# A change to a kernel

A Trainium2 kernel in raw Bass. Each change is traced through the code before it is run; then its result is given, and at the end why.

## The inputs

From the reference program:

~~~python
D_MODEL = 1024
BATCH = 1
SEQ = 1024
DEPTH = 1
DEC_BATCH = 8
DEC_SEQ = 1
PAST_LEN = 8192
PAGE_SIZE = 128
EPS = 1e-6
POOL_GROUPS = 4
POOL_IN = D_MODEL // 2
POOL_GC = POOL_IN // POOL_GROUPS
POOL_OUT_GC = D_MODEL // POOL_GROUPS
POOL_WINDOWS = (2, 4, 8, 16)
POOL_HIST = max(POOL_WINDOWS) - 1
RET_HEADS = 4
RET_DK = D_MODEL // 8
RET_DV = D_MODEL // RET_HEADS
RET_CHUNK = 128
ROPE_BASE = 10000.0
N_GROUPS = 4
EXPERTS_PER_GROUP = 8
N_EXPERTS = N_GROUPS * EXPERTS_PER_GROUP
TOP_K_EXPERT = 2
D_EXPERT = D_MODEL // 4
MOE_BLOCK = 128
QK_W = RET_HEADS * RET_DK
V_W = RET_HEADS * RET_DV
IN_SPLITS = (POOL_IN, POOL_IN + QK_W, POOL_IN + 2 * QK_W, POOL_IN + 2 * QK_W + V_W, POOL_IN + 2 * QK_W + V_W + D_MODEL)
IN_WIDTH = POOL_IN + 2 * QK_W + V_W + 2 * D_MODEL
kernel_name = 'hybrid_pool_retention_hmoe_step'
_drawn_inputs = setup_inputs
def setup_inputs(seed: int = 0) -> dict:
    key = jax.random.key(seed)
    ks = jax.random.split(key, 18)
    def nrm(k, shape, scale):
        return jax.random.normal(k, shape, jnp.float32) * scale
    return {
        'x_prompt': nrm(ks[0], (BATCH, SEQ, D_MODEL), 1.0),
        'x_sample': nrm(ks[1], (DEC_BATCH, DEC_SEQ, D_MODEL), 1.0),
        'state_pool': nrm(ks[2], (DEPTH, DEC_BATCH, POOL_HIST, POOL_IN), 1.0),
        'state_ret': nrm(ks[3], (DEPTH, DEC_BATCH, RET_HEADS, RET_DK, RET_DV), 0.5),
        'g_mix': 1.0 + nrm(ks[4], (DEPTH, D_MODEL), 0.05),
        'w_in': nrm(ks[5], (DEPTH, D_MODEL, IN_WIDTH), D_MODEL ** -0.5),
        'w_pool': nrm(ks[6], (DEPTH, POOL_GROUPS, POOL_GC, POOL_OUT_GC), POOL_GC ** -0.5),
        'pool_scale': 1.0 + nrm(ks[7], (DEPTH, D_MODEL), 0.1),
        'ret_gn': 1.0 + nrm(ks[8], (DEPTH, D_MODEL), 0.05),
        'w_out': nrm(ks[9], (DEPTH, D_MODEL, D_MODEL), D_MODEL ** -0.5),
        'g_ffn': 1.0 + nrm(ks[10], (DEPTH, D_MODEL), 0.05),
        'w_grp': nrm(ks[11], (DEPTH, D_MODEL, N_GROUPS), D_MODEL ** -0.5),
        'w_exp': nrm(ks[12], (DEPTH, D_MODEL, N_GROUPS, EXPERTS_PER_GROUP), D_MODEL ** -0.5),
        'w1': nrm(ks[13], (DEPTH, N_EXPERTS, D_MODEL, D_EXPERT), D_MODEL ** -0.5),
        'w3': nrm(ks[14], (DEPTH, N_EXPERTS, D_MODEL, D_EXPERT), D_MODEL ** -0.5),
        'w2': nrm(ks[15], (DEPTH, N_EXPERTS, D_EXPERT, D_MODEL), D_EXPERT ** -0.5),
        'g_final': 1.0 + nrm(ks[16], (D_MODEL,), 0.05),
    }
def setup_inputs(seed=0):
    import zlib
    import numpy as np
    out = dict(_drawn_inputs(seed))
    spreads = {}
    factors = {}
    for name, (base, spread) in spreads.items():
        noise = np.random.default_rng([zlib.crc32(name.encode()), seed]).standard_normal(out[name].shape)
        drawn = base * np.exp(spread * noise) if base else spread * noise
        out[name] = __import__('jax').numpy.asarray(drawn.astype(out[name].dtype))
    for name, factor in factors.items():
        out[name] = (out[name] * factor).astype(out[name].dtype)
    return out
~~~

## The kernel

This version passes the check below. Parts that the changes do not touch are left out, as marked.

~~~python
from contextlib import ExitStack
import numpy as np
import concourse.bass as bass
from concourse import mybir
F32 = mybir.dt.float32
F32R = mybir.dt.float32r
BF16 = mybir.dt.bfloat16
I32 = mybir.dt.int32
ALU = mybir.AluOpType
ACT = mybir.ActivationFunctionType
AX = mybir.AxisListType.X
P = 128
D = 1024
KT = D // P
SEQ, NB, NTOK = 1024, 8, 1032
NT = 9
CH = SEQ // P
TC = NTOK // 3
H = 4
DV = 256
EPS = 1e-6
HIST = 15
SPAN = HIST + SEQ + 16 * NB
LAST = NTOK - P
Q3 = 96
NE, EPG, FE = 32, 8, 256
SPILL = 16
NBLK = NE + SPILL
SLOTS = 3
MAGIC = float(0x5F3759DF)
PAST = 8192
HCW = 2 * P + 16 + 8
def shape_constants():
    half = P // 2
# ... lines 35 to 37 left out
    cs = np.zeros((P, 2, NTOK), np.float32)
# ... lines 39 to 43 left out
    scale = P ** -0.5
    hc = np.zeros((P, H, HCW), np.float32)
# ... lines 46 to 79 left out
KMASK = QMASK + NB * 32
MISC = KMASK + NB
class Region:
    def __init__(self, nc, start, size):
        self.nc, self.at, self.end, self.where = nc, start, start + size, {}
    def place(self, name, shape, dtype):
        t = self.nc.alloc_sbuf_tensor_at(name, list(shape), dtype, offset=self.at)
        self.where[name] = self.at
        self.at += -(-int(np.prod(shape[1:])) * 4 // 32) * 32
        assert self.at <= self.end, (name, self.at - self.end)
        return t
class Steps:
    def __init__(self, eng, sem, carrier=None):
        self.eng, self.sem, self.carrier, self.base, self.n = eng, sem, carrier, 0, 0
    def do(self, ins):
        ins.then_inc(self.sem, 1)
        self.n += 1
        self.eng.wait_ge(self.sem, self.base + self.n)
        if self.carrier is not None:
            self.eng.sem_inc(self.carrier, 1)
    def round_(self, start, index, per):
        self.base, self.n = start + index * per, 0
def newton_rsqrt(steps, eng, x, y, half, t, rounds=3):
    steps.do(eng.tensor_scalar(half, x, -0.5, None, ALU.mult))
    for r in range(rounds):
        steps.do(eng.tensor_tensor(t, y, y, ALU.mult))
        steps.do(eng.tensor_tensor(t, t, half, ALU.mult))
        steps.do(eng.tensor_scalar(t, t, 1.5, None, ALU.add))
        last = eng.tensor_tensor(y, y, t, ALU.mult)
        if r < rounds - 1:
# ... lines 110 to 115 stand in the diff
def step_kernel(nc, x_prompt, x_sample, state_pool, state_ret, g_mix, w_in, w_pool, pool_scale, ret_gn,
                w_out, g_ffn, w_grp, w_exp, w1, w3, w2, g_final, c_cs, c_hc, c_misc,
                y_prompt, y_sample, pool_p, ret_p, pool_s, ret_s):
    w_in = w_in[0].rearrange("(k p) n -> p k n", p=P)
    w_out = w_out[0].rearrange("(k p) n -> p k n", p=P)
    x_p = x_prompt[0]
    x_s = x_sample.rearrange("b o d -> (b o) d")
    mixed_d = nc.dram_tensor("mixed_d", [NTOK, D], F32).ap()
    h2_d = nc.dram_tensor("h2_d", [NTOK, D], F32).ap()
    part_d = nc.dram_tensor("part_d", [2 * NTOK, D], F32).ap()
    with ExitStack() as ctx:
        def sem(name):
            return ctx.enter_context(nc.semaphore(name))
        banks = [ctx.enter_context(nc.psum_tensor(f"bank{i}", [P, 512], F32)) for i in range(8)]
# ... lines 130 to 133 left out
        misc = whole.place("misc", [P, MISC], F32)
        small = whole.place("small", [P, 96], F32)
        bits = whole.place("bits", [P, 32], I32)
        at_hT = whole.at
        hT = [whole.place(n, [P, KT, NTOK], F32R) for n in ("hT_hi", "hT_lo")]
        at_W = whole.at
        wuqk = [whole.place(n, [P, 3, KT, P], F32R) for n in ("wuqk_hi", "wuqk_lo")]
        at_vg = whole.at
        wvg = [whole.place(n, [P, 3, KT, DV], F32R) for n in ("wvg_hi", "wvg_lo")]
        raw = [whole.place(f"raw{i}", [P, 512], F32) for i in range(3)]
# ... lines 144 to 151 stand in the diff
        gn_b = rb.place("gn_b", [P, D], F32)
        line = [rb.place(f"line{i}", [P, SPAN + 1], F32) for i in range(3)]
        qT = rb.place("qT", [P, NTOK], F32)
        kT = rb.place("kT", [P, NTOK], F32)
# ... lines 156 to 172 left out
        hist = nc.alloc_sbuf_tensor_at("hist", [P, P], F32, offset=rb.where["scm1"])
# ... lines 174 to 197 left out
        rc.at = max(rc.at, at_small + 4 * (3 * D + 2 * D + 4 * D + 4 * FE + 5 * FE))
# ... lines 199 to 224 left out
        xg = [rx.place(f"xg{i}", [P, D], F32) for i in range(SLOTS)]
        yb = [rx.place(f"y{i}", [P, D], F32) for i in range(2)]
# ... lines 227 to 231 left out
        assert rx.at <= rc.where["vec"], (rx.at, rc.where["vec"])
        rf = Region(nc, at_W, 2 * 3 * KT * (P + DV) * 4)
        NPART, NZ = 5, 4
        parts = [rf.place(f"parts{i}", [P, 2, D], F32) for i in range(NPART)]
        zt = [rf.place(f"z{i}", [P, D], F32) for i in range(NZ)]
        gfin_b = rf.place("gfin_b", [P, D], F32)
# ... lines 238 to 244 stand in the diff
            return hc[:, bass.ds(h, 1), a:a + n].rearrange("p a b -> p (a b)")
        def head_col(j):
            return small[:, NOW + j:NOW + j + 1]
        const_in = [sem("const_in_a"), sem("const_in_b")]
        x_in = [sem(f"x_in{t}") for t in range(NT)]
        raw_in = [sem(f"raw_in{i}") for i in range(3)]
        misc_in = sem("misc_in")
# ... lines 252 to 262 left out
        part_out = [sem(f"part_out{i}") for i in range(SLOTS)]
        part_in = [sem(f"part_in{i}") for i in range(NPART)]
        gfin_in = sem("gfin_in")
# ... lines 266 to 272 stand in the diff
            "sq_done", "h_hi", "w_hi", "u_ev", "hist_ev", "ut_ev", "kz_ev", "v_ev", "sig_done",
            "m_hi", "sq2_done", "h2a_ev", "exp_done", "up_hi", "down_hi", "xT_hi_ev", "sig2_done", "aT_hi_ev",
# ... lines 275 to 281 stand in the diff
            "rstd3_done", "y2_done")}
        by_pool = {n: sem(n) for n in (
            "rms_ready", "sgn_done", "sum_done", "gathered_init", "icol_done", "jcol_done",
            "parts_ready", "y_done")}
        by_sp = {n: sem(n) for n in ("head_stored",)}
        S = {**by_pe, **by_act, **by_dve, **by_pool, **by_sp}
        steps_dve, steps_f, steps_pool = sem("steps_dve"), sem("steps_f"), sem("steps_pool")
        carrier = {n: sem(f"carry_{n}") for n in ("pool", "sp", "dve")}
        def begin(eng, own):
            for s in own.values():
                eng.sem_inc(s, 1)
        def after(n):
            return max(n, 0) + 1 if isinstance(n, int) else n + 1
        def carried(eng, who):
            eng.sem_inc(carrier[who], 1)
# ... lines 297 to 305 left out
        def load_piece(eng, q, h, n):
            eng.wait_ge(S["w_lo"], after(n - 2))
            src, _, (k, w) = piece(q, h)
            eng.dma_start(raw[q % 3][:, :].rearrange("p (k n) -> p k n", k=k), src).then_inc(raw_in[q % 3], 16)
# ... lines 310 to 371 left out
        def down_piece(s, j):
            at = (slice(None), j % 2, slice(j // 2 * 512, (j // 2 + 1) * 512))
# ... lines 374 to 423 left out
        def stage_c_sp(sp):
# ... lines 425 to 471 left out
            for n, t in enumerate(ORDER):
                dst = y_prompt[0, t * P:(t + 1) * P, :] if t < CH else y_sample.rearrange("b o d -> (b o) d")
# ... lines 474 to 480 left out
        def stage_c_act(act):
# ... lines 482 to 494 left out
            def step(t, s):
# ... lines 496 to 502 left out
                act.activation(junk_c[:, :], row_tile(x2, t), ACT.Square,
                               accum_out=small[:, SS + s:SS + s + 1]).then_inc(S["sq2_done"], 1)
# ... lines 505 to 549 left out
            def step_m(b, s, g):
                last = isinstance(b, int) and b == NE - 1
# ... lines 552 to 588 left out
            for n in range(NT):
# ... lines 590 to 594 left out
                for u in {3: (0, 1, 2), 6: (3, 4, 5), 8: (6,)}.get(n, ()):
                    act.wait_ge(S["rstd3_done"], after(u // 3 + 1))
                    y_stored_before(act, u)
                    act.activation(zt[u % NZ][rows_of(u), :], x2[rows_of(u), ORDER[u], :], ACT.Identity,
                                   scale=small[rows_of(u), RS + u:RS + u + 1]).then_inc(S["z_done"], 1)
        def three(pe, out, lhs, rhs, first, last):
            pe.matmul(out, lhs[0], rhs[0], start=first, stop=False)
            pe.matmul(out, lhs[0], rhs[1], start=False, stop=False)
            return pe.matmul(out, lhs[1], rhs[0], start=False, stop=last)
        def stage_c_pe(pe, last_samples):
            pe.wait_ge(S["sig_done"], after(9 * H))
            def mixed_over(t, s):
                for b in range(2):
# ... lines 608 to 610 left out
                    for j in range(4):
                        mm = pe.transpose(banks[b][:, j * P:(j + 1) * P], mi[s][:, (4 * b + j) * P:(4 * b + j + 1) * P],
                                          ident)
                    mm.then_inc(S["ct_mm"], 1)
            def out_product(t, s, ks=range(KT)):
# ... lines 616 to 618 left out
                for k in ks:
                    if is_first(t, 1):
                        pe.wait_ge(S["w_lo"], after(WOUT0 + (2 * k + 2 if k < 3 else 4 + k)))
                    for xi, wi in ((0, 0), (0, 1), (1, 0)):
                        for n in range(2):
                            mm = pe.matmul(banks[4 - 2 * s + n][:, :], mT[s][xi][:, k, :],
# ... lines 625 to 628 left out
            def h2_over(t, s):
                pe.wait_ge(S["h2_done"], after(t + 1))
                for b in range(2):
                    pe.wait_ge(S["lg_done" if b == 0 else "h2b_ev"], after(t))
                    for j in range(4):
                        k = 4 * b + j
                        mm = pe.transpose(banks[6 + b][:, j * P:(j + 1) * P], h2[s][:, k * P:(k + 1) * P], ident)
                    mm.then_inc(S["t2_mm"], 1)
            def router(t, s):
# ... lines 638 to 641 left out
                for k in range(KT):
                    mm = pe.matmul(banks[6][:, 0:36], h2T[s][:, k, :], wr[:, k, :], start=(k == 0),
# ... lines 644 to 677 left out
            for i in range(2 * NT):
                mm = pe.matmul(banks[2][:, 0:3 * NBLK], slot_hot[:, i, :], planes[:, i, :], start=(i == 0),
                               stop=(i == 2 * NT - 1))
            mm.then_inc(S["list_mm"], 1)
            def x_over(b, slot, used):
                pe.wait_ge(xg_in[slot], 16 * used)
                view = xg[slot][:, :].rearrange("p (d k) -> p k d", k=KT)
                for n in range(2):
                    pe.wait_ge(S["xT_lo_ev"], after(2 * (b - 1) + n + 1))
                    for j in range(4):
                        mm = pe.transpose(banks[n][:, j * P:(j + 1) * P], view[:, 4 * n + j, :], ident)
                    mm.then_inc(S["xt2_mm"], 1)
            def up(b, slot, s2):
                pe.wait_ge(S["a_done"], after(b - 1))
                out = banks[2 + s2][:, :].rearrange("p (j f) -> p j f", j=2)
                for k in range(KT):
# ... lines 694 to 697 left out
                    mm = three(pe, out, [t[:, k, :] for t in xT[s2]], [hi, lo], k == 0, k == KT - 1)
                    mm.then_inc(S["up_used"], 1)
            def a_over(b, s2):
# ... lines 701 to 703 left out
                for i in range(2):
                    mm = pe.transpose(banks[4][:, i * P:(i + 1) * P], view[:, i, :], ident)
                mm.then_inc(S["at_mm"], 1)
            def down(b, slot, s2):
                pe.wait_ge(S["aT_lo_ev"], after(b + 1))
                pe.wait_ge(S["y_ev"], after(2 * b))
                for j in range(4):
                    pe.wait_ge(S["down_lo"], after(4 * b + j + 1))
                    _, hi, lo = down_piece(slot, j)
                    mm = three(pe, banks[5 + j // 2][:, :], [t[:, j % 2, :] for t in aT[s2]], [hi, lo], j % 2 == 0,
# ... lines 714 to 732 left out
        def low_mixed(dve, t, s):
            for b in range(2):
                dve.wait_ge(S["m_hi"], after(2 * t + b + 1))
                at = (slice(None), slice(4 * b, 4 * b + 4), slice(None))
# ... lines 737 to 739 left out
        def stage_c_dve(dve, done):
# ... lines 741 to 750 left out
            def step(t, s, start, index):
# ... lines 752 to 759 left out
                dst = row_tile(x2, t)
                for n in range(2):
                    half = slice(n * 512, (n + 1) * 512)
# ... lines 763 to 766 left out
                ms, rs = small[:, MS + s:MS + s + 1], small[:, RS + s:RS + s + 1]
# ... lines 768 to 818 left out
            def step_m(b, s, g):
                last = isinstance(b, int) and b == NE - 1
# ... lines 821 to 853 left out
            def norms(i):
                a, b = 3 * i, 3 * i + 3
                dve.wait_ge(S["sq3_done"], after(b))
                ms, rs = small[:, MS + a:MS + b], small[:, RS + a:RS + b]
# ... lines 858 to 971 left out
        def stage_c_pool(pool):
# ... lines 973 to 1001 left out
            def scatter(b, slot, used, s2):
# ... lines 1003 to 1010 left out
                pool.indirect_dma_start(
                    out=part_d, out_offset=bass.IndirectOffsetOnAxis(ap=jcol[slot][:, :], axis=0),
                    in_=yb[s2][:, :], in_offset=None,
                    bounds_check=2 * NTOK - 1, oob_is_err=False).then_inc(part_out[slot], 16)
# ... lines 1015 to 1023 left out
            def more(b, i):
                pool.wait_ge(S["xt2_mm"], after(2 * b))
                carried(pool, "pool")
# ... lines 1027 to 1029 left out
                carried(pool, "pool")
# ... lines 1031 to 1034 left out
                r = rows_of(n)
                pool.wait_ge(S["z_done"], after(n + 1))
                pool.tensor_tensor(zt[n % NZ][r, :], zt[n % NZ][r, :], gfin_b[r, :], ALU.mult)\
                    .then_inc(S["y_done"], 1)
# ... lines 1039 to 1059 stand in the diff
            def store_states(h, g):
                sp.wait_ge(S["s_upd"], after(4 * h + g + 1))
                carried(sp, "sp")
                sp.dma_start(states(ret_s, h, g), sst[g % 2][:, :, :]).then_inc(ss_out[g % 2], 16)
            def load_states(h, g):
                if g >= 2:
                    sp.wait_ge(S["so_mm"], after(4 * h + g - 1))
                    carried(sp, "sp")
                    sp.wait_ge(ss_out[g % 2], 32 * h + 16)
                    carried(sp, "sp")
# ... lines 1070 to 1085 left out
            def head(h, first, last):
# ... lines 1087 to 1100 left out
                sp.dma_start(ps_b[:, :], pool_scale[0:1, bass.ds(h * DV, DV)].to_broadcast([P, DV]))\
                    .then_inc(misc_in, 16)
# ... lines 1103 to 1111 left out
                if not first:
                    sp.wait_ge(S["so_mm"], after(4 * h))
# ... lines 1114 to 1117 left out
                carried(sp, "sp")
                sp.dma_start(pool_p[0, 0, :, bass.ds(h * P, P)], uout[P - HIST:P, 0, :]).then_inc(u_out, 16)
                sp.dma_start(pool_s[0, :, HIST - 1:HIST, bass.ds(h * P, P)].rearrange("b a c -> (b a) c"),
                             uout[15:P:16, 1, :]).then_inc(u_out, 16)
                sp.wait_ge(S["state_new"], after(8 * h + 8))
                carried(sp, "sp")
# ... lines 1124 to 1127 left out
                head(h, False, False)
            head(H - 1, False, True)
            tail(H - 1, lambda i: first_loads_c(sp, i))
            sp.wait_ge(fixed_out, 16)
# ... lines 1132 to 1137 stand in the diff
        @block.scalar
# ... lines 1139 to 1176 stand in the diff
                    bank = banks[n % 2]
                    if n < 2:
                        act.activation(line[0][:, HIST + n * TC:HIST + (n + 1) * TC], bank[:, 0:TC], ACT.Copy)\
                            .then_inc(S["u_ev"], 1)
                    else:
# ... lines 1182 to 1188 stand in the diff
                act.activation(tail[:, :, 0:HIST], banks[4][:, 0:NB * HIST].rearrange("p (b s) -> p b s", b=NB),
                               ACT.Copy).then_inc(S["hist_ev"], 1)
                act.wait_ge(S["ut_mm"], after(h + 1))
                act.wait_ge(S["head_stored"], after(h))
                act.activation(uout[:, :, :], banks[5][:, 0:2 * P].rearrange("p (a n) -> p a n", a=2), ACT.Copy)\
                    .then_inc(S["ut_ev"], 1)
                act.wait_ge(S["now_ready"], after(h + 1))
                for c in range(NT):
                    lo = 0 if c < CH else Q3
                    act.wait_ge(S["kt_mm"], after(9 * h + c + 1))
                    if c == 0:
                        act.wait_ge(S["kblk_done"], after(h))
                    else:
                        act.wait_ge(S["kv_mm"], after(8 * h + c - 1))
                    act.activation(kz[c % 2][lo:P, :], banks[4][lo:P, 0:P], ACT.Copy if c == CH else ACT.Identity,
                                   scale=P ** -0.5 if c == CH else head_col(0)).then_inc(S["kz_ev"], 1)
                    if 1 <= c <= 6:
                        if c == 1:
                            act.wait_ge(S["uqk_mm"], after(9 * h + 9))
# ... lines 1208 to 1211 left out
                    act.wait_ge(S["v_mm"], after(9 * h + c + 1))
                    if c < 2:
                        act.wait_ge(S["so_mm"], after(4 * h))
                    else:
                        act.wait_ge(S["kv_mm"], after(8 * h + c - 1))
                    act.activation(vb[c % 2][:, :], banks[2 + c % 2][:, 0:DV], ACT.Copy).then_inc(S["v_ev"], 1)
# ... lines 1218 to 1222 left out
                head(h, False, False)
            head(H - 1, False, True)
            stage_c_act(act)
        @block.tensor
# ... lines 1227 to 1241 stand in the diff
                    pe.wait_ge(S["s_upd"], after(4 * h + g - 1))
                    for i in range(2):
                        mm = pe.matmul(banks[2 + g % 2][:, i * DV:(i + 1) * DV], kblk[Q3:P, 2 * g + i, :],
                                       vb[0][Q3:P, :], start=True, stop=True)
                    mm.then_inc(S["skv_mm"], 1)
                def read(g):
                    pe.wait_ge(S["s_upd"], after(4 * h + g + 1))
                    for i in range(2):
                        b = 2 * g + i
                        mm = pe.matmul(banks[6][Q3:P, 0:DV], qm[:, b, :], sst[g % 2][:, i, :],
                                       start=(b == 0), stop=(b == NB - 1))
                    mm.then_inc(S["so_mm"], 1)
                if n == 0:
                    pe.wait_ge(S["kblk_done"], after(h + 1))
                    pe.wait_ge(S["v_ev"], after(9 * h + 9))
                    pe.wait_ge(S["qm_done"], after(h + 1))
                    grow(0)
                    grow(1)
                elif n <= 4:
                    if n == 1:
                        pe.wait_ge(S["o_used"], after(9 * h + 8))
                        pe.matmul(banks[6][Q3:P, DV:2 * DV], ps32[:, :], wp[:, :], start=True, stop=True)
# ... lines 1264 to 1278 stand in the diff
                        pe.wait_ge(S["u_ev"], after(3 * h + n - 1))
                    else:
                        pe.wait_ge(S["qk_ev"], after(6 * h + n - 4))
                    if tc == 0:
                        pe.wait_ge(S["w_lo"], after(18 * h + 2 * (j + 1)))
                    out = banks[n % 2][:, 0:TC]
                    for k in range(KT):
                        mm = three(pe, out, [w[:, j, k, :] for w in wuqk],
                                   [x[:, k, tc * TC:(tc + 1) * TC] for x in hT], k == 0, k == KT - 1)
                    mm.then_inc(S["uqk_mm"], 1)
                    if n == 5:
                        pe.wait_ge(misc_in, 48 * h + 48)
                        pe.wait_ge(S["kz_ev"], after(9 * h))
                        pe.transpose(banks[4][:, 0:NB * HIST], hist[0:NB * HIST, :],
                                     ident[0:NB * HIST, 0:NB * HIST]).then_inc(S["ht_mm"], 1)
                pe.wait_ge(S["hist_ev"], after(h + 1))
                pe.wait_ge(S["u_ev"], after(3 * h + 3))
                pe.wait_ge(S["scm_done"], after(8 * h))
                pe.transpose(banks[5][:, 0:P], line[0][:, HIST + SEQ - P:HIST + SEQ], ident)
                pe.transpose(banks[5][:, P:2 * P], line[0][:, HIST + SEQ:SPAN], ident).then_inc(S["ut_mm"], 1)
                def before(c):
                    pe.wait_ge(S["kz_ev"], after(9 * h + c))
                    at = c * P if c < CH else LAST
                    pe.transpose(banks[4][:, 0:P], kT[:, at:at + P], ident).then_inc(S["kt_mm"], 1)
                    if c == CH:
                        return
                    if c == 0:
                        pe.wait_ge(S["ut_ev"], after(h + 1))
                        pe.wait_ge(S["qk_ev"], after(6 * h + 6))
                    pe.wait_ge(S["scm_done"], after(8 * h + c))
                    pe.matmul(banks[5][:, 0:P], kT[:, at:at + P], qT[:, at:at + P], start=True, stop=True)\
                        .then_inc(S["sc_mm"], 1)
                def project(c):
# ... lines 1312 to 1319 left out
                    at = c * P if c < CH else LAST
                    gates, v = banks[(9 + c) % 2], banks[2 + c % 2]
                    gates = gates[:, :].rearrange("p (a n) -> p a n", a=2)
                    for k in range(KT):
                        x = [t[:, k, at:at + P] for t in hT]
                        for xi, wi in ((0, 0), (0, 1), (1, 0)):
                            first, last = k == 0 and xi + wi == 0, k == KT - 1 and xi == 1
# ... lines 1327 to 1330 left out
                def attend(c):
# ... lines 1332 to 1339 left out
                    if c > 0:
                        pe.wait_ge(S["qx_done"], after(7 * h + c))
                        pe.wait_ge(S["state_new"], after(8 * h + c))
                        o = pe.matmul(banks[6][:, 0:DV], qx[s][:, :], state[:, :], start=False, stop=True)
                    o.then_inc(S["o_mm"], 1)
                    pe.wait_ge(S["kz_ev"], after(9 * h + c + 1))
                    pe.wait_ge(S["state_new"], after(8 * h + c))
                    pe.matmul(banks[7][:, 0:DV], kz[s][:, :], vb[s][:, :], start=True, stop=True)\
                        .then_inc(S["kv_mm"], 1)
# ... lines 1349 to 1359 left out
            stage_c_pe(pe, lambda n: attend_samples(H - 1, n))
        def low_piece(dve, q):
            _, (hi, lo), (k, w) = piece(q, 0)
            dve.tensor_tensor(lo, raw[q % 3][:, :].rearrange("p (k n) -> p k n", k=k), hi, ALU.subtract)\
                .then_inc(S["w_lo"], 1)
        @block.vector
        def _(dve):
            begin(dve, by_dve)
            steps = Steps(dve, steps_dve)
            steps.do(dve.memset(line[0][:, 0:HIST], 0.0))
# ... lines 1370 to 1420 stand in the diff
                s = c % 2
                if c < CH:
                    dve.wait_ge(S["o_mm"], after(8 * h + c + 1))
                else:
                    dve.wait_ge(S["so_mm"], after(4 * h + 4))
# ... lines 1426 to 1430 left out
                steps.do(dve.bn_stats(small[r, STAT:STAT + 6], o))
                carried(dve, "dve")
                steps.do(dve.bn_aggr(small[r, MEAN:MEAN + 2], small[r, STAT:STAT + 6]))
                steps.do(dve.tensor_scalar(small[r, VAR:VAR + 1], small[r, VAR:VAR + 1], EPS, None, ALU.add))
                steps.do(rsqrt_guess(steps, dve, small[r, VAR:VAR + 1], small[r, GUESS:GUESS + 1], bits[r, 9:10]))
            def finish_rest(h, c):
# ... lines 1437 to 1439 left out
                newton_rsqrt(steps, dve, small[r, VAR:VAR + 1], small[r, GUESS:GUESS + 1], small[r, HALF:HALF + 1],
                             small[r, TMP:TMP + 1]).then_inc(S["rstd_done"], 1)
                dve.wait_ge(S["rstd_done"], after(9 * h + c + 1))
                dve.tensor_scalar(onorm[r, :], o, small[r, MEAN:MEAN + 1], small[r, GUESS:GUESS + 1],
                                  ALU.subtract, ALU.mult).then_inc(S["o_used"], 1)
# ... lines 1445 to 1447 left out
            def tail(h, between):
                n = steps.n
                for g in range(4):
                    dve.wait_ge(S["skv_mm"], after(4 * h + g + 1))
                    dve.wait_ge(ss_in[g % 2], 32 * h + 16 * (g // 2) + 16)
                    dve.scalar_tensor_tensor(
                        out=sst[g % 2][:, :, :], in0=sst[g % 2][:, :, :], scalar=head_col(2),
                        in1=banks[2 + g % 2][:, :].rearrange("p (a n) -> p a n", a=2), op0=ALU.mult, op1=ALU.add)\
# ... lines 1456 to 1459 left out
            def head(h, first, last):
                steps.round_(before_heads - per_tail, h, per_head)
                if first:
                    steps.n = per_tail
                else:
                    def lows(g):
                        for q in range(6 + 3 * g, 9 + 3 * g):
                            dve.wait_ge(S["w_hi"], after(18 * h + q + 1))
                            low_piece(dve, q)
                    tail(h - 1, lows)
                dve.wait_ge(S["kz_ev"], after(9 * h))
# ... lines 1471 to 1490 stand in the diff
                    dve.wait_ge(S["sc_mm"], after(8 * h + c + 1))
                    if c > 1:
                        dve.wait_ge(S["o_mm"], after(8 * h + c - 1))
                    dve.tensor_tensor(scm[c % 2][:, :], banks[5][:, 0:P], head_tab(h, 0, P), ALU.mult)\
                        .then_inc(S["scm_done"], 1)
                    if c > 0:
                        dve.tensor_tensor(qx[c % 2][:, :], qT[:, c * P:(c + 1) * P], head_tab(h, P, P), ALU.mult)\
                            .then_inc(S["qx_done"], 1)
                def pool_means():
                    dve.wait_ge(S["u_ev"], after(3 * h + 3))
                    dve.wait_ge(S["hist_ev"], after(h + 1))
                    u, a, b = line[0], line[1], line[2]
                    steps.do(dve.tensor_tensor(a[:, 1:SPAN], u[:, 1:SPAN], u[:, 0:SPAN - 1], ALU.add))
                    for level, (src, dst, lo, gap) in enumerate(((a, b, 3, 2), (b, a, 7, 4), (a, b, 15, 8))):
# ... lines 1505 to 1512 left out
                    dve.tensor_copy(ps32[:, 24:32], a[:, HIST + SEQ + HIST:SPAN:16]).then_inc(S["pool_ready"], 1)
                def grow_state(c):
                    dve.wait_ge(S["kv_mm"], after(8 * h + c + 1))
# ... lines 1516 to 1556 left out
            tail(H - 1, lows)
            finish_rest(H - 1, CH)
            stage_c_dve(dve, before_heads + H * per_head)
        @block.gpsimd
# ... lines 1561 to 1570 stand in the diff
                        s = c % 2
                        pool.wait_ge(S["sig_done"], after(9 * h + c + 1))
                        carried(pool, "pool")
                        pool.tensor_tensor(sgn[s], sgn[s], gn_b[:, bass.ds(h * DV, DV)],
# ... lines 1575 to 1580 left out
                    carried(pool, "pool")
                    if c1 >= 2:
                        pool.wait_ge(mix_out[s], 16 * ((5 - s) * h + (c1 - 2) // 2 + 1))
                        carried(pool, "pool")
                    pool.tensor_tensor(mixed[s][:, :], onorm[:, :], pgate[:, :], ALU.add).then_inc(S["sum_done"], 1)
                    pool.wait_ge(S["sum_done"], after(9 * h + c1 + 1))
                    carried(pool, "pool")
                    if c1 < CH:
                        dst, src = mixed_d[c1 * P:(c1 + 1) * P, bass.ds(h * DV, DV)], mixed[s][:, :]
                    else:
                        dst, src = mixed_d[SEQ:NTOK, bass.ds(h * DV, DV)], mixed[s][120:P, :]
                    pool.dma_start(dst, src).then_inc(mix_out[s], 16)
# ... lines 1593 to 1619 left out
~~~

## The check

Each version is built for the chip and then run in the instruction-level simulator with its race detector on. The run must end, and the outputs must be finite and agree with the reference within bounds. A version can fail by a data race, a semaphore race, a deadlock, NaN or inf, wrong values, a read of memory that it has not written, or a refusal by the build. The simulator fills memory that was never written with NaN and refuses most reads of bytes that still belong to an earlier tile.

## Change 1, to the kernel above

~~~diff
--- before.py
+++ after.py
@@ -110,6 +110,17 @@
             steps.do(last)
     return last
 NEWTON = 12
+def rsqrt_columns(steps, eng, mean, v, half, y, t, rounds=3):
+    eng.tensor_scalar(half, mean, -0.5, -0.5 * EPS, ALU.mult, ALU.add)
+    steps.do(eng.tensor_scalar(v, mean, EPS, None, ALU.add))
+    steps.do(eng.tensor_scalar(y.bitcast(I32), v.bitcast(I32), -0.5, MAGIC, ALU.mult, ALU.add))
+    for r in range(rounds):
+        steps.do(eng.tensor_tensor(t, y, half, ALU.mult))
+        steps.do(eng.tensor_tensor(t, t, y, ALU.mult))
+        last = eng.scalar_tensor_tensor(out=y, in0=t, scalar=1.5, in1=y, op0=ALU.add, op1=ALU.mult)
+        if r < rounds - 1:
+            steps.do(last)
+    return last
 def rsqrt_guess(steps, eng, x, y, shifted):
     steps.do(eng.tensor_scalar(shifted, x.bitcast(I32), 1, None, ALU.logical_shift_right))
     return eng.tensor_scalar(y.bitcast(I32), shifted, -1.0, MAGIC, ALU.mult, ALU.add)
@@ -144,8 +155,8 @@
         at_small = whole.at
         ra = Region(nc, at_vg, 2 * 3 * KT * DV * 4)
         xall = ra.place("xall", [P, NT, D], F32)
-        gmix_b = ra.place("gmix_b", [P, D], F32)
         junk_a = ra.place("junk_a", [P, D], F32)
+        gmix = ra.place("gmix", [P, P], F32)
         rb = Region(nc, at_small, whole.end - at_small)
         cs = rb.place("cs", [P, 2, NTOK], F32)
         hc = rb.place("hc", [P, H, HCW], F32)
@@ -238,7 +249,13 @@
         junk_f = rf.place("junk_f", [P, D], F32)
         SS, MS, RS = 0, 9, 18
         HX, TX = 27, 36
-        STAT, MEAN, VAR, GUESS, HALF, TMP, NOW = 48, 54, 55, 56, 57, 58, 60
+        STAT, MEAN, VAR, GUESS, HALF, TMP, NOW, GCOL = 48, 54, 55, 56, 57, 58, 60, 72
+        GROUP = 3 * P
+        FIRST = [(j, tc) for tc in range(3) for j in range(3)]
+        def group_cols(g):
+            return slice(g * GROUP, min((g + 1) * GROUP, NTOK))
+        def turned(g, k):
+            return banks[2 + (KT * g + k) % 6]
         ident = misc[:, IDENT:IDENT + P]
         HC0 = 2 * P + 16
         def head_tab(h, a, n):
@@ -266,7 +283,7 @@
         y_out = [sem(f"y_out{i}") for i in range(NZ)]
         mix_out = [sem(f"mixed_out{i}") for i in range(2)]
         by_pe = {n: sem(n) for n in (
-            "xt_mm", "uqk_mm", "g_mm", "v_mm", "kt_mm", "sc_mm", "o_mm", "kv_mm", "skv_mm", "so_mm",
+            "xt_mm", "g_col_mm", "uqk_mm", "g_mm", "v_mm", "kt_mm", "sc_mm", "o_mm", "kv_mm", "skv_mm", "so_mm",
             "ht_mm", "ut_mm", "ct_mm", "w_mm", "t2_mm", "l_mm", "count_mm", "list_mm", "xt2_mm",
             "at_mm", "up_used", "down_used")}
         by_act = {n: sem(n) for n in (
@@ -275,7 +292,7 @@
             "y_ev", "sq3_done",
             "z_done")}
         by_dve = {n: sem(n) for n in (
-            "zeroed", "rms_guessed", "normed", "now_ready", "h_lo", "w_lo", "qk_ev", "wp_ready", "pool_ready", "scm_done", "qx_done",
+            "zeroed", "normed", "g_col", "now_ready", "h_lo", "w_lo", "qk_ev", "wp_ready", "pool_ready", "scm_done", "qx_done",
             "state_new", "rstd_done", "o_used", "on_ready", "pg_ready", "kblk_done", "qm_done", "s_upd",
             "m_lo", "x2_done", "h2_done", "h2b_ev", "lg_done", "exp_ready", "chosen_done",
             "hot_done", "routed", "up_lo", "down_lo", "xT_lo_ev", "a_done", "aT_lo_ev", "x3_done",
@@ -1039,21 +1056,29 @@
         @block.sync
         def _(sp):
             begin(sp, by_sp)
-            for t in range(NT):
-                rows = P if t < CH else NB
-                src = x_p[t * P:(t + 1) * P, :] if t < CH else x_s
-                sp.dma_start(xall[0:rows, t, :], src).then_inc(x_in[t], 16)
-                if t == 2:
-                    sp.dma_start(gmix_b[:, :], g_mix[0:1, :].to_broadcast([P, D])).then_inc(const_in[0], 16)
-                    sp.dma_start(misc[:, :], c_misc).then_inc(const_in[0], 16)
-                    for q in range(3):
-                        load_piece(sp, q, 0, q)
+            def load_tile(t):
+                sp.dma_start(xall[:, t, :], x_p[t * P:(t + 1) * P, :]).then_inc(x_in[t], 16)
+            load_tile(0)
+            sp.dma_start(misc[:, 0:P], c_misc[:, 0:P]).then_inc(const_in[0], 16)
+            sp.dma_start(gmix[0:KT, :], g_mix[0].rearrange("(k p) -> k p", p=P)).then_inc(const_in[0], 16)
+            load_tile(1)
+            load_tile(2)
+            load_piece(sp, 0, 0, 0)
+            load_piece(sp, 1, 0, 1)
+            load_tile(3)
+            load_piece(sp, 2, 0, 2)
+            load_tile(4)
+            load_tile(5)
             for q in range(3, 6):
                 load_piece(sp, q, 0, q)
-                if q == 5:
-                    sp.dma_start(cs[:, :, :], c_cs).then_inc(const_in[1], 16)
-                    sp.dma_start(hc[:, :, :], c_hc).then_inc(const_in[1], 16)
-                    sp.dma_start(gn_b[:, :], ret_gn[0:1, :].to_broadcast([P, D])).then_inc(const_in[1], 16)
+            load_tile(6)
+            load_tile(7)
+            sp.dma_start(xall[0:P - NB, CH, :], x_p[LAST:SEQ, :]).then_inc(x_in[CH], 16)
+            sp.dma_start(xall[P - NB:P, CH, :], x_s).then_inc(x_in[CH], 16)
+            sp.dma_start(cs[:, :, :], c_cs).then_inc(const_in[1], 16)
+            sp.dma_start(misc[:, P:MISC], c_misc[:, P:MISC]).then_inc(const_in[1], 16)
+            sp.dma_start(hc[:, :, :], c_hc).then_inc(const_in[1], 16)
+            sp.dma_start(gn_b[:, :], ret_gn[0:1, :].to_broadcast([P, D])).then_inc(const_in[1], 16)
             sp.dma_start(pool_s[0, :, 0:HIST - 1, :], state_pool[0, :, 1:HIST, :]).then_inc(fixed_out, 16)
             def states(d, h, g):
                 return d[0, 2 * g:2 * g + 2, bass.ds(h, 1)].rearrange("b a d v -> d (b a) v")
@@ -1132,6 +1157,8 @@
             stage_c_sp(sp)
         def round_piece(act, q, h, n):
             act.wait_ge(raw_in[q % 3], slot_count(h, q))
+            if q == 6:
+                act.wait_ge(S["xt_mm"], after(3 * KT))
             _, (hi, _lo), (k, w) = piece(q, 0)
             act.activation(hi, raw[q % 3][:, :].rearrange("p (k n) -> p k n", k=k), ACT.Copy)\
                 .then_inc(S["w_hi"], 1)
@@ -1139,38 +1166,52 @@
         def _(act):
             begin(act, by_act)
             act.wait_ge(S["zeroed"], after(1))
+            act.activation(small[:, SS:SS + 1], small[:, SS:SS + 1], ACT.Square).then_inc(S["sq_done"], 1)
             def square(t):
-                rows = P if t < CH else NB
-                act.wait_ge(x_in[t], 16)
-                act.wait_ge(S["sq_done"], after(t))
-                act.activation(junk_a[0:rows, :], xall[0:rows, t, :], ACT.Square,
-                               accum_out=small[0:rows, SS + t:SS + t + 1]).then_inc(S["sq_done"], 1)
-            def high_tile(t):
-                rows = P if t < CH else NB
-                for b in range(2):
-                    act.wait_ge(S["xt_mm"], after(2 * t + b + 1))
-                    bank = banks[4 + 2 * (t % 2) + b][:, :].rearrange("p (k n) -> p k n", k=4)[:, :, 0:rows]
-                    act.activation(hT[0][:, 4 * b:4 * b + 4, t * P:t * P + rows], bank, ACT.Copy)\
-                        .then_inc(S["h_hi"], 1)
+                act.wait_ge(x_in[t], 32 if t == CH else 16)
+                act.wait_ge(S["sq_done"], after(t + 1))
+                act.activation(junk_a[:, :], xall[:, t, :], ACT.Square, scale=D ** -0.5,
+                               accum_out=small[:, SS + t:SS + t + 1]).then_inc(S["sq_done"], 1)
+            def high_group(g, ks):
+                at = group_cols(g)
+                for k in ks:
+                    act.wait_ge(S["xt_mm"], after(KT * g + k + 1))
+                    act.activation(hT[0][:, k, at], turned(g, k)[:, 0:at.stop - at.start], ACT.Identity,
+                                   scale=small[:, GCOL + k:GCOL + k + 1]).then_inc(S["h_hi"], 1)
             for t in range(3):
                 square(t)
-            for q in range(3):
+            for q in range(2):
                 round_piece(act, q, 0, q)
-            for t in range(3):
-                high_tile(t)
-                square(3 + t)
-            for t in range(6, NT):
-                square(t)
-            for t in range(3, NT):
-                high_tile(t)
-                if t < 6:
-                    round_piece(act, t, 0, t)
+            square(3)
+            round_piece(act, 2, 0, 2)
+            square(4)
+            act.wait_ge(S["g_col"], after(1))
+            high_group(0, range(0, 2))
+            square(5)
+            for q in range(3, 6):
+                high_group(0, range(2 * q - 4, 2 * q - 2))
+                round_piece(act, q, 0, q)
+            def between_u(n):
+                if n == 0:
+                    square(6)
+                elif n == 1:
+                    square(7)
+                    square(8)
+                    high_group(1, range(KT))
+                else:
+                    high_group(2, range(KT))
+                    for q in range(6, 12):
+                        round_piece(act, q, 0, q)
             def head(h, first, last):
                 act.wait_ge(S["v_mm"], after(9 * h))
                 for n in range(3):
-                    for q in range(6 + 3 * n, 9 + 3 * n) if not first else range(6, 9) if n == 2 else ():
-                        round_piece(act, q, h, None)
-                    act.wait_ge(S["uqk_mm"], after(9 * h + n + 1))
+                    if first:
+                        between_u(n)
+                        act.wait_ge(S["uqk_mm"], after(3 * n + 1))
+                    else:
+                        for q in range(6 + 3 * n, 9 + 3 * n):
+                            round_piece(act, q, h, None)
+                        act.wait_ge(S["uqk_mm"], after(9 * h + n + 1))
                     if n == 0:
                         act.wait_ge(S["pool_ready"], after(h))
                         act.wait_ge(S["ut_mm"], after(h))
@@ -1182,7 +1223,7 @@
                         act.activation(line[0][:, HIST + 2 * TC:HIST + SEQ], bank[:, 0:TC - NB], ACT.Copy)
                         act.activation(line[0][:, HIST + SEQ + HIST:SPAN:16], bank[:, TC - NB:TC], ACT.Copy)\
                             .then_inc(S["u_ev"], 1)
-                for q in range(9 if first else 15, 18):
+                for q in range(12 if first else 15, 18):
                     round_piece(act, q, h, None)
                 act.wait_ge(S["ht_mm"], after(h + 1))
                 tail = line[0][:, HIST + SEQ:SPAN].rearrange("p (b s) -> p b s", s=16)
@@ -1227,15 +1268,16 @@
         def _(pe):
             begin(pe, by_pe)
             pe.wait_ge(const_in[0], 32)
-            def h_over(t):
-                rows = P if t < CH else NB
-                pe.wait_ge(S["normed"], after(t + 1))
-                for b in range(2):
-                    pe.wait_ge(S["h_lo"], after(2 * (t - 2) + b + 1))
-                    for j in range(4):
-                        k = 4 * b + j
-                        mm = pe.transpose(banks[4 + 2 * (t % 2) + b][:, j * P:j * P + rows],
-                                          xall[0:rows, t, k * P:(k + 1) * P], ident[0:rows, 0:rows])
+            pe.transpose(banks[0][:, 0:KT], gmix[0:KT, :], ident[0:KT, 0:KT]).then_inc(S["g_col_mm"], 1)
+            def h_over(g):
+                for k in range(KT):
+                    pe.wait_ge(S["h_lo"], after(KT * g + k - 5))
+                    out = turned(g, k)
+                    for t in range(3 * g, 3 * g + 3) if g < 2 else (CH, 6, 7):
+                        if k == 0:
+                            pe.wait_ge(S["normed"], after((t if g < 2 else CH) + 1))
+                        at = (t % 3) * P if t < CH else 2 * P - (P - NB)
+                        mm = pe.transpose(out[:, at:at + P], xall[:, t, k * P:(k + 1) * P], ident)
                     mm.then_inc(S["xt_mm"], 1)
             def attend_samples(h, n):
                 def grow(g):
@@ -1264,15 +1306,34 @@
                     read(n - 1)
                     if n <= 2:
                         grow(n + 1)
+            def first_products():
+                for i, (j, tc) in enumerate(FIRST):
+                    if i in (0, 2, 4):
+                        h_over(i // 2)
+                    if i == 0:
+                        pe.wait_ge(S["g_col"], after(1))
+                    elif i >= 2:
+                        j2, tc2 = FIRST[i - 2]
+                        pe.wait_ge(S["u_ev" if j2 == 0 else "qk_ev"], after(tc2 + 1 if j2 == 0 else 2 * tc2 + j2))
+                    out = banks[i % 2][:, 0:TC]
+                    for k in range(KT):
+                        if tc == 0 and k % 4 == 0:
+                            pe.wait_ge(S["w_lo"], after(2 * j + k // 4 + 1))
+                        if j == 0:
+                            pe.wait_ge(S["h_lo"], after(KT * tc + k + 1))
+                        mm = three(pe, out, [w[:, j, k, :] for w in wuqk],
+                                   [x[:, k, tc * TC:(tc + 1) * TC] for x in hT], k == 0, k == KT - 1)
+                    mm.then_inc(S["uqk_mm"], 1)
+                    if i == 6:
+                        pe.wait_ge(misc_in, 48)
+                        pe.transpose(banks[4][:, 0:NB * HIST], hist[0:NB * HIST, :],
+                                     ident[0:NB * HIST, 0:NB * HIST]).then_inc(S["ht_mm"], 1)
             def head(h, first):
-                for n in range(9):
+                if first:
+                    first_products()
+                for n in range(9 if not first else 0):
                     j, tc = n // 3, n % 3
-                    if first and n < 3:
-                        for t in range(3 * n, 3 * n + 3):
-                            h_over(t)
-                        pe.wait_ge(S["h_lo"], after(6 * (n + 1)))
-                    elif not first:
-                        attend_samples(h - 1, n)
+                    attend_samples(h - 1, n)
                     if n < 2:
                         pe.wait_ge(S["sig_done"], after(9 * h))
                     elif n < 5:
@@ -1370,51 +1431,50 @@
             steps.do(dve.memset(ps32[:, :], 0.0))
             steps.do(dve.memset(small[:, :], 1.0))
             dve.sem_inc(S["zeroed"], 1)
-            def rms_guess(a, b):
-                dve.wait_ge(S["sq_done"], after(b))
-                ms, rs = small[:, MS + a:MS + b], small[:, RS + a:RS + b]
-                steps.do(dve.tensor_scalar(ms, small[:, SS + a:SS + b], 1.0 / D, EPS, ALU.mult, ALU.add))
-                return ms, rs, rsqrt_guess(steps, dve, ms, rs, bits[:, a:b])
-            def rms(a, b):
-                ms, rs, last = rms_guess(a, b)
-                steps.do(last)
-                steps.do(newton_rsqrt(steps, dve, ms, rs, small[:, HX + a:HX + b], small[:, TX + a:TX + b]))
-            def normalise(t):
-                rows = P if t < CH else NB
-                dve.scalar_tensor_tensor(out=xall[0:rows, t, :], in0=xall[0:rows, t, :],
-                                         scalar=small[0:rows, RS + t:RS + t + 1], in1=gmix_b[0:rows, :],
-                                         op0=ALU.mult, op1=ALU.mult).then_inc(S["normed"], 1)
-            def low_tile(t):
-                rows = P if t < CH else NB
-                for b in range(2):
-                    dve.wait_ge(S["h_hi"], after(2 * t + b + 1))
-                    at = (slice(None), slice(4 * b, 4 * b + 4), slice(t * P, t * P + rows))
-                    bank = banks[4 + 2 * (t % 2) + b][:, :].rearrange("p (k n) -> p k n", k=4)[:, :, 0:rows]
-                    dve.tensor_tensor(hT[1][at], bank, hT[0][at], ALU.subtract).then_inc(S["h_lo"], 1)
-            rms(0, 3)
-            dve.wait_ge(const_in[0], 32)
-            for t in range(3):
-                normalise(t)
-            for q in range(3):
+            def normalise(g):
+                for t in range(3 * g, 3 * g + 3):
+                    dve.tensor_scalar(xall[:, t, :], xall[:, t, :], small[:, RS + t:RS + t + 1], None, ALU.mult)\
+                        .then_inc(S["normed"], 1)
+            def low_group(g, ks):
+                at = group_cols(g)
+                for k in ks:
+                    dve.wait_ge(S["h_hi"], after(KT * g + k + 1))
+                    dve.scalar_tensor_tensor(out=hT[1][:, k, at], in0=turned(g, k)[:, 0:at.stop - at.start],
+                                             scalar=small[:, GCOL + k:GCOL + k + 1], in1=hT[0][:, k, at],
+                                             op0=ALU.mult, op1=ALU.subtract).then_inc(S["h_lo"], 1)
+            def low_first(q):
                 dve.wait_ge(S["w_hi"], after(q + 1))
                 low_piece(dve, q)
-            for t in range(3):
-                low_tile(t)
-            rms(3, 6)
-            for t in range(3, 6):
-                normalise(t)
-            rms_guess(6, NT)[2].then_inc(S["rms_guessed"], 1)
-            for t in range(3, 6):
-                low_tile(t)
-            dve.wait_ge(S["rms_ready"], after(1))
-            for t in range(6, NT):
-                normalise(t)
-            for t in range(6, NT):
-                dve.wait_ge(S["w_hi"], after(t - 2))
-                low_piece(dve, t - 3)
-                low_tile(t)
-            dve.wait_ge(const_in[1], 48)
+            dve.wait_ge(S["g_col_mm"], after(1))
+            dve.tensor_copy(small[:, GCOL:GCOL + KT], banks[0][:, 0:KT]).then_inc(S["g_col"], 1)
+            dve.wait_ge(S["g_col"], after(1))
+            dve.wait_ge(S["sq_done"], after(4))
+            steps.do(rsqrt_columns(steps, dve, *(small[:, at:at + 3] for at in (SS, MS, HX, RS, TX))))
+            normalise(0)
+            low_first(0)
+            low_first(1)
+            low_group(0, range(0, 2))
+            for q in range(2, 6):
+                low_first(q)
+                if q < 5:
+                    low_group(0, range(2 * q - 2, 2 * q))
             before_heads = steps.n
+            def between_qk(n):
+                if n == 0:
+                    dve.wait_ge(S["rms_ready"], after(1))
+                    normalise(1)
+                    low_group(1, range(KT))
+                    dve.wait_ge(const_in[1], 64)
+                elif n == 1:
+                    dve.wait_ge(S["rms_ready"], after(2))
+                    normalise(2)
+                elif n == 2:
+                    low_group(2, range(KT))
+                    low_first(6)
+                    low_first(7)
+                else:
+                    for q in ((8, 9), (10, 11), (12, 13, 14))[n - 3]:
+                        low_first(q)
             per_head, per_tail = 165, 5 + NEWTON
             def finish(h, c):
                 r = slice(0 if c < CH else Q3, P)
@@ -1471,20 +1531,23 @@
                 dve.wait_ge(S["s_upd"], after(4 * h))
                 dve.tensor_copy(small[:, NOW:NOW + 8], head_tab(h, HC0, 8)).then_inc(S["now_ready"], 1)
                 for n in range(3, 9):
-                    dve.wait_ge(S["uqk_mm"], after(9 * h + n + 1))
+                    i, j, tc = n, n // 3, n % 3
+                    if first:
+                        between_qk(n - 3)
+                        i, j, tc = [(i, j, tc) for i, (j, tc) in enumerate(FIRST) if j > 0][n - 3]
+                    dve.wait_ge(S["uqk_mm"], after(9 * h + i + 1))
                     dve.wait_ge(S["qk_ev"], after(6 * h + n - 3))
-                    bank, dst = banks[n % 2], (qT, kT)[(n - 3) // 3]
-                    at = slice((n % 3) * TC, (n % 3 + 1) * TC)
+                    bank, dst = banks[i % 2], (qT, kT)[j - 1]
+                    at = slice(tc * TC, (tc + 1) * TC)
                     dve.tensor_tensor(dst[:, at], bank[:, 0:TC], cs[:, 0, at], ALU.mult)
                     dve.tensor_tensor(rot[0:64, :], bank[64:P, 0:TC], cs[64:P, 1, at], ALU.mult)
                     steps.do(dve.tensor_tensor(rot[64:P, :], bank[0:64, 0:TC], cs[0:64, 1, at], ALU.mult))
                     dve.tensor_tensor(dst[:, at], dst[:, at], rot[:, :], ALU.add).then_inc(S["qk_ev"], 1)
-                    if first:
-                        for q in range(2 * n, 2 * n + 2):
-                            dve.wait_ge(S["w_hi"], after(q + 1))
-                            low_piece(dve, q)
-                    elif n == 3:
+                    if n == 3 and not first:
                         finish_rest(h - 1, CH)
+                if first:
+                    for q in range(15, 18):
+                        low_first(q)
                 dve.wait_ge(misc_in, 48 * h + 48)
                 dve.tensor_tensor(wp[:, :], wp_raw[:, :], ps_b[:, :], ALU.mult).then_inc(S["wp_ready"], 1)
                 def scores(c):
@@ -1561,10 +1624,14 @@
         def _(pool):
             begin(pool, by_pool)
             steps = Steps(pool, steps_pool, carrier["pool"])
-            pool.wait_ge(S["rms_guessed"], after(1))
-            newton_rsqrt(steps, pool, *(small[:, a + 6:a + NT] for a in (MS, RS, HX, TX)))\
-                .then_inc(S["rms_ready"], 1)
-            pool.wait_ge(const_in[1], 48)
+            for a in (3, 6):
+                mean, ms, rs, half, t = (small[:, at + a:at + a + 3] for at in (SS, MS, RS, HX, TX))
+                pool.wait_ge(S["sq_done"], after(a + 4))
+                carried(pool, "pool")
+                steps.do(pool.tensor_scalar(ms, mean, EPS, None, ALU.add))
+                steps.do(pool.tensor_scalar(rs.bitcast(I32), ms.bitcast(I32), -0.5, MAGIC, ALU.mult, ALU.add))
+                newton_rsqrt(steps, pool, ms, rs, half, t).then_inc(S["rms_ready"], 1)
+            pool.wait_ge(const_in[1], 64)
             def head(h):
                 for c in range(NT + 1):
                     if c < NT:
~~~

### Trace

1. Hunks in order.
   - `rsqrt_columns`: a new DVE chain.
   - `gmix_b` goes, and `gmix` [P,P] takes its place in region `ra`.
   - `GCOL` = 72 in `small`, with `FIRST`, `group_cols` and `turned` (banks 2 to 7).
   - Semaphores: `g_col_mm` and `g_col` are new, and `rms_guessed` is gone.
   - SP: loads are reordered, `misc` is split, tile 8 becomes 120 + 8 rows, and `const_in[1]` now totals 64.
   - ACT: a warm-up Square, scaled squares, `high_group`, and a wait before piece 6.
   - PE: `g_col` transpose, grouped `h_over`, `first_products`.
   - DVE: prologue rewritten, `between_qk` added, head loop reindexed.
   - Pool: two rsqrt rounds, then a wait for 64.

2. `rsqrt_columns`: `half` is written without an increment. Is it read too early? Its first reader, `t = y*half`, follows waits on two later DVE instructions, and the Trainium skill's page on TensorE gives VectorE's queue as strict FIFO. The algebra is y(1.5 - 0.5(m+EPS)y²). The guess is -0.5·bits + MAGIC in fp32, which Newton rounds absorb. The chain counts 10 steps plus the outer one, all before `before_heads = steps.n`, so the base follows.

3. Columns: SS 0–8, MS 9–17, RS 18–26, HX 27–35, TX 36–44, STAT 48 up to NOW 60–67, and GCOL 72–79, inside 96. There is no overlap among the printed names.

4. Region `ra`: 9·4096 + 4096 + 512 = 41472 bytes of 49152, so it fits. Pieces 6 and up overwrite it. `act.wait_ge(S["xt_mm"], after(3 * KT))` makes ACT wait for all 24 transposed columns, and ACT's own squares come earlier in its stream. The last PE reads of `xall` are covered.

5. `sq_done`: begin gives 1 and the warm-up gives 2. square(0) waits 2 and square(8) waits 10. DVE waits 5, which means squares 0 to 2 are done. Pool waits 8 for a=3 and 11 for a=6, meaning six and nine squares. `rms_ready` goes 1, 2, 3, and DVE waits 2 and then 3. All agree. Tile 8 waits for 32 because two DMAs fill it.

6. Group 2: columns 768 to 1031 are 264 wide. Tile 8 holds tokens 904 to 1031 and lands at 256 - 120 = 136 up to 264, since 904 - 768 = 136. Tiles 6 and 7 then overwrite 0 to 256 with the same tokens' values, in PE order. The samples survive in 256 to 263. Every transpose has all 128 input rows loaded.

7. Bank reuse: index i uses bank 2 + i%6, and PE waits `h_lo` after(i-5), so index 6 waits for index 0's low half. That is the previous user. `g_col_mm` uses bank 0, and product 0 waits `g_col`. Product 2 waits `u_ev` after(1), and product 3 waits `qk_ev` after(1), for FIRST[1]=(1,0). Product 8 waits for FIRST[6]=(0,2), that is `u_ev` after(3). The hist transpose into bank 4 follows product 6, whose waits cover `h_lo` for k up to 7 of group 2, index 23, so bank 4's last use, index 20, is over.

8. Could the engines lock? SP's piece 5 waits `w_lo` after(3), which DVE supplies in low_first(2), after columns 0 and 1. ACT supplies those before piece 3. ACT square(6) waits for tile 6, which SP sends after piece 5. Group 1 needs DVE normalise(1), which needs Pool's first round, which needs squares 3 to 5, and these are ahead of it in ACT. Product 1 finishes before h_over(1), so DVE's between_qk(0) can drain group 1 and then take product 1. No cycle shows in the printed lines.

9. Moved loads. `misc` 0:P is in `const_in[0]` with `gmix`, total 32. IDENT's value is left out; the split suits IDENT=0. The rest of `misc`, `cs`, `hc` and `gn_b` add 64 to `const_in[1]`. Which waits cover them? Pool waits 64 before its head. DVE used to run `dve.wait_ge(const_in[1], 48)` before `before_heads`; that line is removed, and the 64 now stands inside between_qk(0), after `low_group(1, range(KT))`.

10. Does DVE read any of those buffers earlier? Head 0 sets its steps, waits `kz_ev` after(0)=1 and `s_upd` after(0)=1, both met by begin's increments, and then runs `dve.tensor_copy(small[:, NOW:NOW + 8], head_tab(h, HC0, 8)).then_inc(S["now_ready"], 1)`. `head_tab` is a view of `hc`. Only afterwards does the loop at n=3 call between_qk(0) and reach the wait. So the copy reads `hc` columns HC0 to HC0+7 with no wait on its DMA.

11. Does anything order it indirectly? DVE's last wait before the copy is `w_hi` after(6), from low_first(5). That follows `raw_in` for piece 5, an earlier DMA. SP issues tiles 6 and 7, both parts of tile 8, `cs`, `misc` and `hc` after piece 5. Issue order is not completion order, and here the `hc` DMA is not even issued before the one awaited. The skill's page on DMA says only a completion semaphore orders a reader. Nothing closes this suspicion.

12. Timing of the two accesses: SP has no wait between piece 5 and the `hc` DMA, while DVE must wait for piece 5 to land and be rounded. So the DMA is probably in flight, behind about 2.5 MB of tiles and `cs`, when the copy reads. If the bytes have not landed they are NaN. Both signs have the same cause, an unordered write and read of `hc`.

13. Remaining DVE places. `cs` is first read in the n=3 body, after the wait for 64. With first set, the low pieces are 6, 7 at n=5, then 8, 9, then 10, 11, then 12 to 14, and then 15 to 17. Every piece is taken once. QK picks from FIRST give i = 1, 2, 4, 5, 7, 8 only if `j > 0`: FIRST is (0,0),(1,0),(2,0),(0,1) and so on, which gives exactly those. `qk_ev` counts n-3 agree.

14. Weighing. The arithmetic, bank rotation and counts hold in the printed lines. The `NOW` copy has lost its wait on every schedule. The race detector should report the `hc` DMA write against the DVE read. NaN, or a read of unwritten bytes, is the second possible face of the same fault. The forecast is a data race on `hc`.

Verdict before the run: it fails with a data race (chance of passing: 4 in 100).

### Result

The version read memory that it had not written, or went out of bounds.

~~~text
RuntimeError: Attempt to read data for sbuf tensor hc_65 (id: 23) accessed memory that's uninitialized
~~~

## Trying a fix

Steps 10 to 12 found this fault. The message names sbuf tensor `hc_65` (id 23) read while uninitialized: `head_tab(h, HC0, 8)` in the `NOW` copy precedes the wait for 64. Head 0's copy must follow that wait; moving it there keeps group 1 ahead of the constants.

~~~diff
--- before.py
+++ after.py
@@ -1466,4 +1466,5 @@
                     low_group(1, range(KT))
                     dve.wait_ge(const_in[1], 64)
+                    dve.tensor_copy(small[:, NOW:NOW + 8], head_tab(0, HC0, 8)).then_inc(S["now_ready"], 1)
                 elif n == 1:
                     dve.wait_ge(S["rms_ready"], after(2))
@@ -1530,5 +1531,6 @@
                 dve.wait_ge(S["kz_ev"], after(9 * h))
                 dve.wait_ge(S["s_upd"], after(4 * h))
-                dve.tensor_copy(small[:, NOW:NOW + 8], head_tab(h, HC0, 8)).then_inc(S["now_ready"], 1)
+                if not first:
+                    dve.tensor_copy(small[:, NOW:NOW + 8], head_tab(h, HC0, 8)).then_inc(S["now_ready"], 1)
                 for n in range(3, 9):
                     i, j, tc = n, n // 3, n % 3
~~~

The wait for 64 covers all four constant DMAs, so `hc` has landed before the copy reads it. `now_ready` still rises once per head, and ACT needs it only after its `ut_ev` work, so no cycle shows. The copy is outside the step count. SP sends the constants after piece 5 with no further wait. What remains is a second fault hidden behind this early stop, perhaps in left-out readers of `misc`. Chance of passing: 83 in 100.

The patched version passed the check.

The clean run confirms that the moved copy closes the `hc` read and that no second fault stopped the check; the patched version was not run on a chip. It cures the fault by order: the copy follows the wait for 64, and group 1's low halves still come before that wait. It gives up no part of the change; head 0's copy merely stands later in DVE's stream. A wait for 64 just before the copy in `head` would also close it, but would put group 1 behind the constants.

## Why change 1 failed

The deciding rule is in the Trainium skill's page on DMA: data has landed only once the full semaphore increment has arrived. Before the change `dve.wait_ge(const_in[1], 48)`, ahead of `before_heads`, covered the three loads that then made up that count, `hc` among them, and so every later read on DVE.

A chip could be harmed: nothing holds the copy back, so the eight per-head columns could be stale SBUF bytes, and `head_col(0)` scales `kz`. That is not run.

The trace in hindsight. Steps 9 to 11 found the true place and cause, but step 14 ranked the outcome wrongly: "The race detector should report the `hc` DMA write against the DVE read", with the unwritten read only "the second possible face". Step 12 had the evidence the other way: the copy waits on nothing issued after piece 5, while the `hc` load stands behind four tile loads, `cs` and the rest of `misc`, and the printed code shows no earlier writer of these bytes. A read that comes before the first write meets the uninitialized check at the read itself, so that should have ranked first.

Step 11's "DVE's last wait before the copy is `w_hi` after(6)" holds only if waits already met are left out: the waits for `kz_ev` and `s_upd` of step 10 come later, but `begin` meets both, so the conclusion stands.

The counts and orders of steps 5, 7, 8 and 13 hold in the printed lines.

To carry over. When a wait on a constant load moves from before a section into a helper called inside it, list every read of the loaded buffers, views such as `head_tab` included, between the old and new places. If the load is the buffer's first write and is issued late, expect an uninitialized read before a race report.
